# A change to a kernel

A Trainium2 kernel in Tile. Each change is traced through the code before it is run; then its result is given, and at the end why.

## The inputs

From the reference program:

~~~python
D_MODEL = 2048
BATCH = 1
SEQ = 256
DEPTH = 1
GRID_W = 64
CTX_LEN = 256
EPS = 1e-6
MLA_HEADS = 8
MLA_Q_RANK = 512
MLA_KV_RANK = 512
MLA_NOPE = 128
MLA_ROPE = 64
MLA_V = 128
MLA_QK = MLA_NOPE + MLA_ROPE
MLA_SCALE = MLA_QK ** -0.5
ROPE_THETA = 10000.0
ATTN_BLOCK = 128
SGU_WIDTH = 512
SGU_GROUPS = 4
SGU_GROUP_DIM = SGU_WIDTH // SGU_GROUPS
SGU_CHUNK = 128
GLA_HEADS = 4
GLA_DK = 64
GLA_DV = 128
GLA_GATE_RANK = 16
GLA_GATE_NORM = 16.0
GLA_CHUNK = 64
MIX_WIDTH = MLA_HEADS * MLA_V + SGU_WIDTH + GLA_HEADS * GLA_DV
IN_SPLITS = (MLA_Q_RANK, MLA_KV_RANK, MLA_ROPE,
             SGU_WIDTH, SGU_WIDTH,
             GLA_HEADS * GLA_DK, GLA_HEADS * GLA_DK,
             GLA_HEADS * GLA_DV, GLA_HEADS * GLA_DV,
             GLA_GATE_RANK, GLA_GATE_RANK)
D_IN = sum(IN_SPLITS)
MOE_GROUPS = 4
MOE_PER_GROUP = 4
MOE_EXPERTS = MOE_GROUPS * MOE_PER_GROUP
MOE_TOPK = 2
D_EXPERT = 1024
kernel_name = 'hybrid_mla_sgu_gla_hmoe_dit'
~~~

The reference program's inputs, by name, type and shape:

~~~text
x: float32 [1, 256, 2048]
c: float32 [1, 2048]
ctx: float32 [1, 256, 2048]
c_ctx: float32 [2048]
norm1_g: float32 [1, 2048]
norm2_g: float32 [1, 2048]
ada_w: float32 [1, 2048, 12288]
ada_b: float32 [1, 12288]
w_in: float32 [1, 2048, 3680]
mla_q_norm: float32 [1, 512]
mla_w_uq: float32 [1, 512, 1536]
mla_kv_norm: float32 [1, 512]
mla_w_ukv: float32 [1, 512, 2048]
mla_q_gain: float32 [1, 192]
mla_k_gain: float32 [1, 192]
sgu_norm: float32 [1, 4, 128]
sgu_w: float32 [1, 4, 128, 128]
sgu_b: float32 [1, 4, 128]
gla_wg_f: float32 [1, 16, 256]
gla_bg_f: float32 [1, 256]
gla_wg_b: float32 [1, 16, 256]
gla_bg_b: float32 [1, 256]
gla_out_norm: float32 [1, 128]
w_out: float32 [1, 2048, 2048]
moe_w_group: float32 [1, 2048, 4]
moe_b_group: float32 [1, 4]
moe_w_expert: float32 [1, 2048, 16]
moe_b_expert: float32 [1, 16]
moe_w1: float32 [1, 16, 2048, 1024]
moe_w3: float32 [1, 16, 2048, 1024]
moe_w2: float32 [1, 16, 1024, 2048]
~~~

## The kernel

This version passes the check below. Parts that the changes do not touch are left out, as marked.

~~~python
import math
from contextlib import ExitStack, nullcontext
import numpy as np
import concourse.bass as bass
import concourse.tile as tile
from concourse import mybir
from concourse.masks import make_identity
F32 = mybir.dt.float32
F32R = mybir.dt.float32r
I32 = mybir.dt.int32
U8 = mybir.dt.uint8
AF = mybir.ActivationFunctionType
OP = mybir.AluOpType
AX = mybir.AxisListType
PSUM = bass.MemoryType.PSUM
D = 2048
KT = 16
SEQ = 256
EPS = 1e-6
HEADS = 8
NQ = 4
KQ = KT // NQ
# ... lines 23 to 67 left out
def merge(*lists):
    items = []
    for li, l in enumerate(lists):
        for i, f in enumerate(l):
            items.append(((i + 0.5) / len(l), li, i, f))
# ... lines 73 to 77 left out
def pairs(rows):
    return rows.rearrange("p (c q i) -> p c i q", q=128, i=2)
class Kern:
# ... lines 81 to 83 left out
        self.tc, self.nc, self.T, self.out = tc, tc.nc, T, out
        self.tables = None
        self.es = ExitStack()
    def pool(self, **kw):
        if kw.get("space") is None:
            kw["reuse_waits"] = "tile"
        return self.tc.tile_pool(**kw)
    def bank(self, tag, bufs, parts=128, cols=512):
        t = self.ps.tile([128, 512], F32, name="ps" + tag, tag="ps" + tag, bufs=bufs)
# ... lines 93 to 97 left out
    def C(self):
        return self.bank("C", 2)
    def split(self, hi, lo, src):
        self.nc.scalar.activation(hi, src, AF.Copy)
        self.nc.vector.tensor_tensor(lo, src, hi, op=OP.subtract)
    def split_scaled(self, hi, lo, src, col):
        c = self.col[:, col:col + 1]
        self.nc.scalar.activation(hi, src, AF.Copy, scale=c)
        self.nc.vector.scalar_tensor_tensor(lo, src, c, hi, op0=OP.mult, op1=OP.subtract)
    def exp(self, *a, **kw):
        with self.tc.issue_after(self.tables.ins) if self.tables else nullcontext():
            self.last_exp = self.nc.scalar.activation(*a, **kw)
    def rstd(self, pool, ssq, n, w, name):
# ... lines 111 to 116 left out
        self.exp(y, t, AF.Exp, scale=-0.5)
# ... lines 118 to 122 left out
    def part(self, src, cols, k0, nk, pools=None):
        nc = self.nc
        n = nk * sum(c[1] - c[0] for c in cols)
        raw = self.rawp.tile([128, 1024], F32, name="raw", tag="raw")
        hip, lop = pools or (self.hip, self.lop)
        hi = hip.tile([128, 1024], F32R, name="hi", tag="hi")
        lo = lop.tile([128, 1024], F32R, name="lo", tag="lo")
        v = lambda a: a[:, :n].rearrange("p (k c) -> p k c", k=nk)
        o = 0
        for c0, c1 in cols:
            self.last_load = nc.sync.dma_start(v(raw)[:, :, o:o + c1 - c0],
                              src[k0 * 128:(k0 + nk) * 128, c0:c1].rearrange("(k p) c -> p k c", p=128))
            o += c1 - c0
        self.split(hi[:, :n], lo[:, :n], raw[:, :n])
        return v(hi), v(lo)
    def stream(self, src, c0, c1, k0, nk, pools=None):
        per = max(1, 1024 // (c1 - c0))
        hs, ls = [], []
        for k in range(0, nk, per):
            n = min(per, nk - k)
            h, l = self.part(src, [(c0, c1)], k0 + k, n, pools)
            hs += [h[:, i] for i in range(n)]
            ls += [l[:, i] for i in range(n)]
        return hs, ls
    def setup(self):
        nc, tc, T = self.nc, self.tc, self.T
        P = self.es.enter_context
        self.cp = P(self.pool(name="const", bufs=1))
        self.ps = P(self.pool(name="ps", bufs=1, space=PSUM))
        self.cw_dram = P(self.pool(name="dram", bufs=1, space=bass.MemoryType.DRAM)).tile([128, 2, 16], F32, name="cw_dram")
        cp = self.cp
        self.ident = cp.tile([128, 128], F32, name="ident")
        make_identity(nc, self.ident)
        self.ones = cp.tile([128, 128], F32, name="ones")
        nc.gpsimd.memset(self.ones, 1.0)
        self.sc = cp.tile([128, 32], F32, name="sc")
        self.cw = cp.tile([128, 2, 16], F32, name="cw")
        self.mod2 = cp.tile([128, 2, KT], F32, name="mod2")
        nc.scalar.preload_act_table_set(LN_EXP_SET)
    def front_pools(self, es):
        P = es.enter_context
        tc = self.tc
        self.rawp = P(self.pool(name="raw", bufs=6))
        self.hip = P(self.pool(name="hi", bufs=3))
        self.lop = P(self.pool(name="lo", bufs=3))
        self.maccp = P(self.pool(name="macc", bufs=1))
        self.zB = P(self.pool(name="zB", bufs=1))
    def phase1(self):
        nc, tc, T = self.nc, self.tc, self.T
        zA = self.xz.tile([128, 2, D], F32, name="zA", tag="z").rearrange("p a c -> p (a c)")
        self.zxA = zA[:, :2 * X_A].rearrange("p (t c) -> p t c", t=2)
        self.swT = zA[:, 2 * X_A + 1152:2 * X_A + 1664].rearrange("p (g c) -> p g c", g=4)
        self.zcA = zA[:, 2 * X_A:2 * X_A + 1152].rearrange("p (t c) -> p t c", t=2)
        self.zxB = self.zB.tile([128, 2, ZB], F32, name="zxB", tag="zb")
        self.zR_guard = self.pool(name="zR", bufs=1, side="right")
        self.zR = self.zR_guard.__enter__()
        self.zxR = self.zR.tile([128, 2, ZO], F32, name="zxR")
        with ExitStack() as ph, ExitStack() as p1:
            zC = ph.enter_context(self.pool(name="zC", bufs=1, side="right"))
# ... lines 182 to 188 stand in the diff
            wrow = self.zxB[0:24, 0, 1024:1280]
            r256 = lambda a: a.rearrange("(k p) -> k p", p=256)
            r128 = lambda a: a.rearrange("(k p) -> k p", p=128)
            nc.sync.dma_start(crow[0:16], r128(T["c"][0]))
            nc.scalar.dma_start(crow[16:32], r128(T["c_ctx"]))
            self.xs = [self.hp.tile([128, 4, 1024], F32, name="xs0", tag="h3"), ip.tile([128, 4, 1024], F32, name="xs1")]
            self.h_new = lambda q: (ip if q == 0 else self.hp).tile([128, 2, KQ, 512], F32R, name=f"hT{q}", tag=f"h{q}")
            nc.scalar.dma_start(vrow[0:16], r128(T["norm1_g"][0]))
            nc.scalar.dma_start(vrow[16:48], r128(T["ada_b"][0, 0:4096]))
            nc.scalar.dma_start(vrow[48:52], r128(T["mla_q_norm"][0]))
            nc.scalar.dma_start(vrow[52:56], r128(T["mla_kv_norm"][0]))
            nc.scalar.dma_start(vrow[56:57], T["mla_q_gain"][0:1, 0:128])
# ... lines 201 to 203 left out
            nc.scalar.dma_start(wrow[8:24], r256(T["ada_b"][0, 3 * D:5 * D]))
            col = self.col = self.cp.tile([128, 139], F32, name="col")
            for row, n, parts in ((crow, 32, ((0, 0, 32),)), (vrow, 59, ((0, 32, 56), (56, 104, 2), (58, 138, 1)))):
                vps = self.B()
                nc.tensor.transpose(vps[:, :n], row, self.ident[:n, :n])
                for a, c0, m in parts:
                    nc.vector.tensor_copy(col[:, c0:c0 + m], vps[:, a:a + m])
            vps = self.B()
            for i in range(2):
                nc.tensor.transpose(vps[:, i * 24:(i + 1) * 24], wrow.rearrange("r (q i) -> r i q", i=2)[:, i], self.ident[:24, :24])
            for i in range(2):
                nc.vector.tensor_copy(col[:, 88:104].rearrange("p (c i) -> p i c", i=2)[:, i], vps[:, i * 24:i * 24 + 8])
                nc.vector.tensor_copy(col[:, 106:138].rearrange("p (c i) -> p i c", i=2)[:, i], vps[:, i * 24 + 8:i * 24 + 24])
            e = sp.tile([128, 32], F32, name="sil_e")
            nc.scalar.activation(e, self.col[:, 0:32], AF.Exp, scale=-1.0)
# ... lines 219 to 228 stand in the diff
                def f():
                    src = (T["x"] if i < 2 else T["ctx"])[0, (i % 2) * 128:(i % 2 + 1) * 128, :]
                    for u in range(2):
                        nc.sync.dma_start(self.xs[u][:, i], src[:, u * 1024:(u + 1) * 1024])
                    for u in range(2):
                        nc.scalar.activation(self.zxB[:, u, :1024], self.xs[u][:, i], AF.Square, accum_out=ssq[:, u, i:i + 1])
                return f
            def scale(u):
                def f():
                    if u == 0:
                        nc.vector.tensor_tensor(ssq[:, 0], ssq[:, 0], ssq[:, 1], op=OP.add)
                        self.r1 = self.rstd(sp, ssq[:, 0], D, 4, "rs1")
# ... lines 241 to 252 stand in the diff
                rest += merge(l, late) + p
                late = h
            weave(win[1:], rest + late)
            p1.close()
            with ExitStack() as pg:
                kp = pg.enter_context(self.pool(name="gk", bufs=1, side="right"))
                wp = pg.enter_context(self.pool(name="gw", bufs=1, side="right"))
                gla = self.gla_steps(kp, wp)
                w1, w2, w3 = ([f for c in self.CH[i] for f in self.w_in_steps(4, KT, c)] for i in range(3))
                for f in w1[:4]:
                    f()
                nq = len(self.w_in_steps(4, KT, self.CH[0][2]))
                gla[0]()
                consts = self.mixer_consts(wp)
                weave(w1[4:-nq], self.fills())
                consts()
                weave(w1[-nq:] + w2, gla[1:self.NG], self.fills())
                weave(w3, gla[self.NG:], self.fills(), [lambda: self.latents(wp)])
    def ada1(self, f0, nf):
# ... lines 272 to 328 stand in the diff
                full = self.sp.tile([128, 512], F32, name="hfull", bufs=2)
                md = st["md"]
                for v in range(2):
# ... lines 332 to 343 stand in the diff
          [([(1088, 1600)], ("zxB", ZU), None), ([(1600, 2112)], ("zxB", ZV), None), ([(3136, 3648)], ("zxB", ZR), None)]]
    def w_in_steps(self, k0, k1, chunk):
        nc = self.nc
        cols, xd, cd = chunk
        w = sum(c[1] - c[0] for c in cols)
        nt = 4 if cd else 2
        per = 4 if w <= 256 else (3 if w <= 341 else 2)
        acc = []
        def part(kk):
            def f():
                if kk == k0:
                    acc.extend(self.A() for _ in range(nt))
                n = min(per, k1 - kk)
                wh, wl = self.part(self.T["w_in"][0], cols, kk, n)
                for t in range(nt):
                    for p in range(3):
                        ww = wl if p == 2 else wh
                        for k in range(n):
                            q, j = divmod(kk + k, KQ)
                            xw = self.hT[q][1 if p == 1 else 0]
                            nc.tensor.matmul(acc[t][:, :w], xw[:, j, t * 128:(t + 1) * 128], ww[:, k],
                                             start=(kk == k0 and p == 0 and k == 0),
                                             stop=(kk + n == k1 and p == 2 and k == n - 1))
                    if kk + n == k1:
                        name, c = xd if t < 2 else cd
                        dst = getattr(self, name)[:, t % 2, c:c + w]
                        if k0 == 0:
                            nc.scalar.activation(dst, acc[t][:, :w], AF.Copy)
# ... lines 372 to 374 left out
        return [part(kk) for kk in range(k0, k1, per)]
    def ada2_steps(self, sec, acc_fn, fin, bias):
        nc = self.nc
        T = self.T
        st = {}
        def step(h, k):
            def f():
                c0 = sec * D + h * 1024
                if k == 0:
                    st["acc"] = acc_fn(h)
                raw = self.rawp.tile([128, 1024], F32, name="raw", tag="raw")
                nc.sync.dma_start(raw, T["ada_w"][0, k * 128:(k + 1) * 128, c0:c0 + 1024])
                a = st["acc"]
                if k == 0 and not bias:
                    i = nc.vector.tensor_scalar(a, raw, self.sc[:, k:k + 1], None, op0=OP.mult)
                else:
                    i = nc.vector.scalar_tensor_tensor(a, raw, self.sc[:, k:k + 1], a, op0=OP.mult, op1=OP.add)
                if k == KT - 1:
                    fin(a, h)
            return f
        return [step(h, k) for h in range(2) for k in range(KT)]
    def row_fin(self, acc, h, bank=None):
        nc = self.nc
        for j in range(2):
# ... lines 399 to 401 left out
            nc.scalar.activation(acc[:, s], a, AF.Copy)
    def col_fin(self, which):
        def f(acc, h):
            nc = self.nc
            a = self.B()
            for k in range(8):
                nc.tensor.matmul(a[:, k:k + 1], pairs(acc)[:, k // 2, k % 2], self.ones[:, 0:1], start=True, stop=True,
                                 skip_group_check=True)
            s = slice(8 * h, 8 * h + 8)
            m = self.mod2[:, which, s]
            c0 = 106 + 16 * which + 8 * h
            nc.vector.tensor_tensor(m, a[:, :8], self.col[:, c0:c0 + 8], op=OP.add)
# ... lines 414 to 416 left out
    def bias_row(self, pool, name, sec):
        r = pool.tile([128, D], F32, name=name)
        self.nc.gpsimd.memset(r, 0.0)
        self.nc.gpsimd.dma_start(r[0:1], self.T["ada_b"][0:1, sec * D:(sec + 1) * D])
        return r
    def make_fills(self):
        def row(name):
            return lambda h: getattr(self, name)[:, h * 1024:(h + 1) * 1024]
        acc = lambda h: self.maccp.tile([128, 1024], F32, name="macc", tag="macc")
# ... lines 426 to 430 left out
        self.fill = [[steps.pop(0) for _ in range(n)] for n in self.PLAN] + [steps]
# ... lines 432 to 435 left out
    def mixer_consts(self, wp):
        nc = self.nc
        T = self.T
# ... lines 439 to 448 left out
        def turn():
            tp = self.B()
            for g in range(4):
                nc.tensor.transpose(tp[:, g * 128:(g + 1) * 128], sw[:, g], self.ident)
            nc.vector.tensor_copy(self.swT.rearrange("p a b -> p (a b)"), tp)
            bt = self.B()
            nc.tensor.transpose(bt[:, :4], sb, self.ident[:4, :4])
# ... lines 456 to 462 left out
    def sgu_steps(self, kp, wp):
# ... lines 464 to 466 left out
        def acts():
            z = [self.zxB[:, t, ZU:ZU + 1024] for t in range(2)], [self.zxB[:, t, ZR:ZR + 512] for t in range(2)]
            last = self.last_exp
            for zs, fn in zip(z, (AF.Gelu_apprx_tanh, AF.Silu)):
                for zz in zs:
                    with self.tc.issue_after(last.ins):
                        last = nc.scalar.activation(zz, zz, fn)
            with self.tc.issue_after(last.ins):
                self.tables = nc.scalar.preload_act_table_set(LN_EXP_SET)
        def norm():
# ... lines 477 to 482 left out
            for i in range(8):
                nc.scalar.activation(z[i], z[i], AF.Copy, scale=r[:, i:i + 1])
# ... lines 485 to 487 left out
        def gate(g):
            def f():
                p = self.C()
# ... lines 491 to 497 left out
    def to_mix(self, kt, z, c0, col=None):
        tp = self.B()
        for t in range(2):
            self.nc.tensor.transpose(tp[:, t * 128:(t + 1) * 128], z[:, t, c0:c0 + 128], self.ident)
        self.mix_put(kt, tp[:, :256], col)
    def mix_put(self, kt, ps, col=None):
        hi, lo = (a[:, kt % 8] for a in self.mix[kt // 8])
        if col is None:
            self.split(hi, lo, ps)
        else:
            self.split_scaled(hi, lo, ps, col)
    def gla_steps(self, kp, wp):
        nc = self.nc
        T = self.T
        st = {}
        Q0, K0, V0, G0 = ZQ, ZK, ZL, ZG
        def prep():
# ... lines 515 to 526 left out
            nc.gpsimd.tensor_copy(sel[:, LV], self.ident)
            wg = kp.tile([33, 4, 2, 64], F32, name="wg")
            nc.gpsimd.memset(wg, 0.0)
            for d, (w, b) in enumerate((("gla_wg_f", "gla_bg_f"), ("gla_wg_b", "gla_bg_b"))):
# ... lines 531 to 533 left out
            st["S"] = [kp.tile([128, 4, 128], F32, name=f"S{i}") for i in range(2)]
        def low_rank():
# ... lines 536 to 539 left out
            for t in range(2):
                nc.tensor.transpose(tp[:32, t * 128:(t + 1) * 128], self.zxR[:, t, G0:G0 + 32], self.ident)
                nc.tensor.transpose(tp[:32, (2 + t) * 128:(3 + t) * 128], self.zcB[:, t, CG:CG + 32], self.ident)
            nc.vector.tensor_copy(zg[:32, 1:], tp[:32])
            st.update(zg=zg)
        def logsig(out, ps, n):
            a = wp.tile([128, 512], F32, name="ls_a", tag="s2", bufs=2)
            nc.scalar.activation(a[:, :n], ps, AF.Abs)
            self.exp(a[:, :n], a[:, :n], AF.Exp, scale=-1.0)
            self.exp(a[:, :n], a[:, :n], AF.Ln, bias=1.0)
            nc.vector.scalar_tensor_tensor(out, ps, 0.0, a[:, :n], op0=OP.min, op1=OP.subtract)
        wgf = lambda: st["wg"].rearrange("p h d e -> p (h d e)")
        def gates(t):
            p = self.C()
# ... lines 554 to 557 left out
        def kstate(t, g, k, extra):
            p = self.C()
            p4 = p.rearrange("p (h d e) -> p h d e", h=4, d=2)
            ke = wp.tile([128, 4, 2, 64], F32, name="ke")
            for d in range(2):
                seq = [(st["tri"][:, 2 + d], g)]
                if extra is not None and extra[0] == d:
                    seq.append((self.ones, extra[1]))
                for i, (m, gg) in enumerate(seq):
                    nc.tensor.matmul(p4[:, :, d], m, gg[:, :, d], start=(i == 0), stop=(i == len(seq) - 1),
                                     skip_group_check=True)
            self.exp(ke.rearrange("p h d e -> p (h d e)"), p, AF.Exp, scale=1.0 / 16)
# ... lines 570 to 573 left out
        def ctx_state():
            g = [gates(2), gates(3)]
            S = [st["S"][i].rearrange("p h e -> p (h e)") for i in range(2)]
            for t in range(2):
                ke = kstate(2 + t, g[t], self.zcB[:, t, CK:CK + 256], (t, g[1 - t]))
                p = self.B()
                for h in range(4):
                    nc.tensor.matmul(p[:, h * 128:(h + 1) * 128], ke[:, h].rearrange("p d e -> p (d e)"),
                                     self.zcB[:, t, CL + h * 128:CL + (h + 1) * 128], start=True, stop=True,
                                     skip_group_check=True)
                if t == 0:
                    nc.scalar.activation(S[0], p, AF.Copy)
                else:
                    nc.vector.tensor_tensor(S[0], S[0], p, op=OP.add)
                    nc.scalar.activation(S[1], S[0], AF.Copy)
        def states():
            for t in range(2):
                g = st["g", t] = gates(t)
                tt = self.B()
                for h in range(4):
                    nc.tensor.matmul(tt[:, h:h + 1], g[:, h].rearrange("p d e -> p (d e)"), self.ones[:, 0:1],
                                     start=True, stop=True, skip_group_check=True)
                tot = wp.tile([128, 4], F32, name="tot", bufs=2)
                self.exp(tot, tt[:, :4], AF.Exp, scale=1.0 / 16)
                ke = kstate(t, g, self.zxR[:, t, K0:K0 + 256], None)
                p = self.B()
                for h in range(4):
                    nc.tensor.matmul(p[:, h * 128:(h + 1) * 128], ke[:, h].rearrange("p d e -> p (d e)"),
                                     self.zxB[:, t, V0 + h * 128:V0 + (h + 1) * 128], start=True, stop=True, skip_group_check=True)
# ... lines 603 to 607 left out
        def tile_in(t):
            def f():
                g = st["g", t]
                p = self.C()
                nc.tensor.matmul(p, st["zg"][:, t * 128:(t + 1) * 128], wgf(), start=True, stop=True)
                gs = wp.tile([128, 4, 2, 64], F32, name="gs", tag="s2", bufs=2)
                logsig(gs.rearrange("p h d e -> p (h d e)"), p, 512)
                nc.scalar.activation(gs[:, :, 0], g[:, :, 0], AF.Copy)
# ... lines 616 to 618 left out
                self.split(fl(gh), fl(gl), gs.rearrange("p h d e -> p (h d e)"))
                st["gs", t] = gh, gl
                pb = self.C()
                p4 = pb.rearrange("p (h d e) -> p h d e", h=4, d=2)
                for d in range(2):
                    nc.tensor.matmul(p4[:, :, d], st["tri"][:, d], g[:, :, d], start=True, stop=True, skip_group_check=True)
                qe = wp.tile([128, 4, 2, 64], F32, name="qe", tag="s2", bufs=2)
                self.exp(qe.rearrange("p h d e -> p (h d e)"), pb, AF.Exp, scale=1.0 / 16)
# ... lines 627 to 631 left out
                for h in range(4):
                    nc.tensor.transpose(tp[:, h * 128:(h + 1) * 128], qe[:, h].rearrange("p d e -> p (d e)"), self.ident)
                qeT = wp.tile([128, 4, 128], F32, name="qeT")
                nc.scalar.activation(fl(qeT), tp, AF.Copy)
                st["qeT", t] = qeT
                for nm, c0 in (("k2", K0), ("q2", Q0)):
                    z = self.zxR[:, t, c0:c0 + 256].rearrange("p (h e) -> p h e", h=4)
                    d2 = wp.tile([128, 4, 2, 64], F32, name="dup", tag="s2", bufs=2)
                    for d in range(2):
                        nc.scalar.activation(d2[:, :, d], z, AF.Copy)
                    tp = self.B()
                    for h in range(4):
                        nc.tensor.transpose(tp[:, h * 128:(h + 1) * 128], d2[:, h].rearrange("p d e -> p (d e)"), self.ident)
                    r = wp.tile([128, 4, 128], F32, name=nm)
                    nc.scalar.activation(fl(r), tp, AF.Copy)
                    st[nm, t] = r
            return f
        def intra(t, h):
            def f():
                gs, k2, q2 = st["gs", t], st["k2", t][:, h], st["q2", t][:, h]
                if h == 0:
                    st["at"] = wp.tile([128, 4, 128], F32, name="at")
# ... lines 654 to 657 left out
                for c0, c1 in ((0, 512), (512, 896)):
                    e = self.C()
                    nc.tensor.matmul(e[:, :c1 - c0], gs[0][:, h], lev[:, c0:c1], start=True, stop=False)
                    nc.tensor.matmul(e[:, :c1 - c0], gs[1][:, h], lev[:, c0:c1], start=False, stop=True)
                    self.exp(Wf[:, c0:c1], e[:, :c1 - c0], AF.Exp, scale=1.0 / 16)
                qw = wp.tile([128, LV, 128], F32, name="qw")
                nc.vector.tensor_tensor(qw, W, st["qm"], op=OP.mult)
                nc.vector.tensor_tensor(qw, qw, q2[:, None, :].to_broadcast([128, LV, 128]), op=OP.mult)
                nc.vector.tensor_tensor(W, W, k2[:, None, :].to_broadcast([128, LV, 128]), op=OP.mult)
                for half in range(2):
                    a = self.C()
                    for i in range(4):
                        l = half * 4 + i
                        kk, qq = (W[:, l], qw[:, l]) if l < LV else (k2, q2)
                        nc.tensor.matmul(a[:, i * 128:(i + 1) * 128], kk, qq, start=True, stop=True, skip_group_check=True)
                    for i in range(4):
                        l = half * 4 + i
                        if l == 0:
                            nc.scalar.activation(at[:, h], a[:, 0:128], AF.Copy)
                        else:
                            nc.vector.copy_predicated(at[:, h], st["sel"][:, l], a[:, i * 128:(i + 1) * 128])
                if h == 3:
                    o = self.B()
                    S = st["S"][t]
                    for hh in range(4):
                        oo = o[:, hh * 128:(hh + 1) * 128]
                        nc.tensor.matmul(oo, at[:, hh], self.zxB[:, t, V0 + hh * 128:V0 + (hh + 1) * 128],
                                         start=True, stop=False, skip_group_check=True)
                        nc.tensor.matmul(oo, st["qeT", t][:, hh], S[:, hh], start=False, stop=True, skip_group_check=True)
                    nc.scalar.activation(self.zxR[:, t, Q0:Q0 + 512], o, AF.Copy)
            return f
        return [prep, low_rank, ctx_state, states] + [f for t in range(2) for f in [tile_in(t)] + [intra(t, h) for h in range(4)]]
    def gla_fin(self, wp):
        nc = self.nc
        def fin(t):
            def f():
# ... lines 694 to 699 left out
                for h in range(4):
                    oh = o[:, h * 128:(h + 1) * 128]
                    nc.scalar.activation(oh, oh, AF.Copy, scale=r[:, h:h + 1])
# ... lines 703 to 705 left out
    def latents(self, wp):
# ... lines 707 to 711 left out
        for i, z in enumerate(src):
            scr = wp.tile([128, 512], F32, name="l_scr", tag="s2", bufs=2)
            nc.scalar.activation(scr, z, AF.Square, accum_out=ssq[:, i:i + 1])
        r = self.rstd(wp, ssq, 512, 6, "l_r")
        for i, z in enumerate(src):
            nc.vector.tensor_scalar(z, z, r[:, i:i + 1], None, op0=OP.mult)
    def mla_steps(self, lp, wp):
        nc = self.nc
        T = self.T
        st = {}
        def prep():
# ... lines 723 to 734 left out
            nc.vector.tensor_tensor(kr, kr, gk[:, None, :].to_broadcast([128, 4, 64]), op=OP.mult)
# ... lines 736 to 738 left out
        def turn(nm, k):
            zs, c0, n = {"cq": (self.lat[:2], 80, 256), "ckv": (self.lat[2:], 84, 512)}[nm]
            def f():
# ... lines 742 to 744 left out
                for i, z in enumerate(zs):
                    nc.tensor.transpose(tp[:, i * 128:(i + 1) * 128], z[:, k * 128:(k + 1) * 128], self.ident)
                hi, lo = st[nm]
                self.split_scaled(hi[:, k], lo[:, k], tp[:, :n], c0 + k)
            return f
        def rot(pe, cs, n):
# ... lines 751 to 754 left out
            for u in range(2):
                nc.vector.tensor_tensor(bv[:, :, :, u], pv[:, :, :, 1 - u], sv[:, :, :, u].to_broadcast([128, n, 2, 16]), op=OP.mult)
            nc.vector.tensor_tensor(pe, pe, cs[:, 0:1].to_broadcast([128, n, 64]), op=OP.mult)
            nc.vector.tensor_tensor(pe, pe, b, op=OP.add)
        def queries(j):
            def mm():
                wh, wl = self.stream(T["mla_w_uq"][0], j * 384, (j + 1) * 384, 0, 4)
                hi, lo = st["cq"]
                ssq = wp.tile([128, 2, 2], F32, name="q_ssq", bufs=2)
                qg = wp.tile([128, 2, 2, 192], F32, name="qg")
                for t in range(2):
                    a = self.A()
                    i = 0
                    for xw, ww in ((hi, wh), (lo, wh), (hi, wl)):
# ... lines 769 to 772 left out
                    nc.scalar.activation(qg[:, t], av, AF.Copy)
# ... lines 774 to 777 left out
            def post():
# ... lines 779 to 786 left out
                for h in range(2):
                    for t in range(2):
                        o = h * 256 + t * 128
                        nc.tensor.transpose(tp[:, o:o + 128], qg[:, t, h, 0:128], self.ident)
                nc.scalar.activation(qT.rearrange("p h t -> p (h t)"), tp, AF.Copy, scale=self.col[:, 104:105])
# ... lines 792 to 795 left out
                for t in range(2):
                    nc.tensor.transpose(tp[:, t * 128:(t + 1) * 128], pe[:, t].rearrange("p h e -> p (h e)"), self.ident)
                nc.scalar.activation(qp, tp[:, :256], AF.Copy)
                st["qT", j], st["qp", j] = qT, qp
            return mm, post
        def keys(j):
            def mm():
                wh, wl = self.stream(T["mla_w_ukv"][0], j * 512, (j + 1) * 512, 0, 4)
                hi, lo = st["ckv"]
# ... lines 805 to 807 left out
                for t in range(4):
                    a = self.A()
                    i = 0
                    for xw, ww in ((hi, wh), (lo, wh), (hi, wl)):
# ... lines 812 to 815 left out
                    nc.scalar.activation(kn[:, t], av[:, :, 0], AF.Copy)
                    nc.scalar.activation(vv[:, t], av[:, :, 1], AF.Copy)
# ... lines 818 to 821 left out
            def post():
                kn, vv, ssq = st.pop(("k", j))
                nc.vector.tensor_tensor(ssq, ssq, st["pe_ssq"][:, :, None].to_broadcast([128, 4, 2]), op=OP.add)
                r = self.rstd(wp, ssq.rearrange("p t h -> p (t h)"), 192, 8, "k_r")
                k8 = kn.rearrange("p t h e -> p (t h) e")
                nc.vector.tensor_tensor(k8, k8, r[:, :, None].to_broadcast([128, 8, 128]), op=OP.mult)
                kpe = wp.tile([128, 4, 2, 64], F32, name="kpe")
                nc.vector.tensor_tensor(kpe, st["kr"][:, :, None, :].to_broadcast([128, 4, 2, 64]),
                                        r.rearrange("p (t h) -> p t h", t=4)[:, :, :, None].to_broadcast([128, 4, 2, 64]), op=OP.mult)
                kT = wp.tile([128, 2, 512], F32, name="kT", bufs=2)
                for h in range(2):
                    tp = self.B()
                    for t in range(4):
                        nc.tensor.transpose(tp[:, t * 128:(t + 1) * 128], kn[:, t, h], self.ident)
                    nc.scalar.activation(kT[:, h], tp, AF.Copy, scale=self.col[:, 105:106])
                kp = wp.tile([128, 512], F32, name="kp", bufs=2)
                tp = self.B()
                for t in range(4):
                    nc.tensor.transpose(tp[:, t * 128:(t + 1) * 128], kpe[:, t].rearrange("p h e -> p (h e)"), self.ident)
                nc.scalar.activation(kp, tp, AF.Copy)
                st["kT", j], st["kp", j], st["v", j] = kT, kp, vv
            return mm, post
        def attend(j, h):
            def f():
# ... lines 846 to 848 left out
                for t in range(2):
                    ts = slice(t * 128, (t + 1) * 128)
                    s = self.C()
# ... lines 852 to 858 left out
                    self.exp(p, s, AF.Exp, scale=r, bias=mx[:, 1:2], accum_out=mx[:, 2:3])
                    nc.vector.reciprocal(mx[:, 0:1], mx[:, 2:3])
                    nc.scalar.activation(p, p, AF.Copy, scale=mx[:, 0:1])
                    tp = self.B()
                    for k in range(4):
                        nc.tensor.transpose(tp[:, k * 128:(k + 1) * 128], p[:, k * 128:(k + 1) * 128], self.ident)
                    nc.scalar.activation(PT[:, :, ts], tp.rearrange("p (k q) -> p k q", k=4), AF.Copy)
# ... lines 866 to 872 left out
    def phase3(self):
        with ExitStack() as p3:
            lp = p3.enter_context(self.pool(name="lp", bufs=1, side="right"))
            wp = p3.enter_context(self.pool(name="lw", bufs=1, side="right"))
# ... lines 877 to 880 left out
            side = sgu[1:] + self.gla_fin(wp) + mx + my
# ... lines 882 to 884 left out
            weave([qs[0][0]] + tk + [qs[0][1], prep, ks[0][0], ks[0][1]], side, self.fills())
            self.x1 = self.xz.tile([128, 2, D], F32, name="x1", tag="z")
# ... lines 887 to 892 left out
    def out_part(self, j, half, c):
        nc = self.nc
        def f():
# ... lines 896 to 898 left out
            wh, wl = self.part(self.T["w_out"][0], [(j * 512, (j + 1) * 512)], half * 8 + c * 2, 2)
            hi, lo = self.mix[half]
            for t in range(2):
                for p, (xw, ww) in enumerate(((hi, wh), (lo, wh), (hi, wl))):
# ... lines 903 to 906 left out
    def out_first(self, j):
        return lambda: [self.nc.scalar.activation(self.x1[:, t, j * 512:(j + 1) * 512], self.oacc[j, 1][t], AF.Copy) for t in range(2)]
    def phase4(self, wp, kp, keep):
        nc = self.nc
        T = self.T
# ... lines 912 to 930 left out
        def load(j):
            def f():
                old[j] = self.rawp.tile([128, 1024], F32, name="raw", tag="raw").rearrange("p (t c) -> p t c", t=2)
                nc.sync.dma_start(old[j], T["x"][0, :, j * 512:(j + 1) * 512].rearrange("(t p) c -> p t c", p=128))
            return f
# ... lines 936 to 940 left out
        def rows(j):
            cs = slice(j * 512, (j + 1) * 512)
            for t in range(2):
                z, a = x1[:, t, cs], self.oacc[j, 0][t]
                if j < 3:
                    TT(z, a, z, op=OP.add)
                    TT(z, z, self.gate1[:, cs], op=OP.mult)
                    TT(z, z, old[j][:, t], op=OP.add)
                else:
                    g = wp.tile([128, 512], F32, name="wo_t", tag="t2", bufs=3)
                    TT(g, a, self.gate1[:, cs], op=OP.mult)
                    TT(z, z, g, op=OP.add)
            xT = []
            for t in range(2):
                scr = wp.tile([128, 512], F32, name="wo_s", tag="t2", bufs=3)
                nc.scalar.activation(scr, x1[:, t, cs], AF.Square, accum_out=ssq[:, t, j:j + 1])
                tp = self.C()
                for k in range(4):
                    nc.tensor.transpose(tp[:, k * 128:(k + 1) * 128], pairs(x1[:, t, cs])[:, k // 2, k % 2], self.ident)
                xT.append(wp.tile([128, 4, 128], F32, name="x1T", bufs=2))
                nc.scalar.activation(xT[t].rearrange("p a b -> p (a b)"), tp, AF.Copy)
            return xT
# ... lines 963 to 989 left out
        last = [self.out_part(3, 0, c) for c in range(4)]
# ... lines 991 to 995 left out
        s2 = kp.tile([128, 2], F32, name="x1_s2")
        nc.vector.tensor_reduce(s2, ssq, axis=AX.X, op=OP.add)
# ... lines 998 to 1015 left out
        self.earlier = keep.tile([128, 4, 4], F32, name="earlier")
        nc.gpsimd.iota(self.earlier, pattern=[[1, 4], [-1, 4]], base=0, channel_multiplier=0, allow_small_or_imprecise_dtypes=True)
        nc.vector.tensor_scalar(self.earlier, self.earlier, 0.0, None, op0=OP.is_gt)
        self.onesr = keep.tile([128, 128], F32R, name="onesr")
        nc.gpsimd.tensor_copy(self.onesr, self.ones)
        self.before = keep.tile([128, 128], F32R, name="before")
    def route(self, lg, kp, keep):
# ... lines 1023 to 1034 left out
        one = new([2, 5, 4], "one")
        nc.vector.tensor_scalar(one, rank, 0.0, None, op0=OP.is_equal)
# ... lines 1037 to 1052 left out
        two = new([2, 5, 4], "two")
        nc.vector.tensor_scalar(two, rank, 1.0, None, op0=OP.is_equal)
        TT(d, two, one, op=OP.subtract)
# ... lines 1056 to 1072 left out
        for t in range(2):
            cw = self.cw[:, t].rearrange("p (g e) -> p g e", g=4)
# ... lines 1075 to 1094 left out
    def up_rows(self, w, ex, c):
        raw = self.chunk().rearrange("p (i f) -> p i f", i=2)
        self.fetch(raw, self.T[w][0, ex, c * 256:(c + 1) * 256, :].rearrange("(p i) f -> p i f", i=2))
        return raw
    def down_rows(self, ex, f):
        raw = self.chunk()
        self.fetch(raw, self.T["moe_w2"][0, ex, f * 128:(f + 1) * 128, :])
        return raw
    def down_cols(self, ex, f, c0, n):
        raw = self.chunk().rearrange("p (a c) -> p a c", a=2)
# ... lines 1105 to 1108 left out
    def moe(self, keep, es):
        nc, tc, T = self.nc, self.tc, self.T
# ... lines 1111 to 1114 left out
        self.mraw.append((4, P(self.pool(name="mraw2", bufs=4))))
        slots, tid, none = self.slots, self.tid, self.none
        TT = nc.vector.tensor_tensor
        st, scat = {}, []
# ... lines 1119 to 1126 left out
        def gather(g, k4):
# ... lines 1128 to 1130 left out
            for k2 in range(2):
                p = self.B()
                for i in range(2):
# ... lines 1134 to 1138 left out
                    act_op(st["xT", g][:, k].rearrange("p e s -> p (e s)"), pi, AF.Identity,
                           scale=self.mod2[:, 1, k:k + 1], bias=self.mod2[:, 0, k:k + 1])
        def marks(g):
            S = st["S"] = wp.tile([128, 2, 4, 2, CAP], F32, name="S")
# ... lines 1143 to 1148 left out
        def places(g):
# ... lines 1150 to 1167 left out
            for j in range(4):
                st["idx"].append(wp.tile([128, 1], I32, name=f"idx{j}"))
# ... lines 1170 to 1177 left out
        def up(x, cs):
# ... lines 1179 to 1181 left out
            for c in cs:
                raws = [self.ahead.pop(0) if self.ahead else self.up_rows(w, x, c) for w in ("moe_w1", "moe_w3")]
# ... lines 1184 to 1206 left out
        def down(x):
            Z = st["Z"] = [self.A() for _ in range(4)]
            st["zs"] = wp.tile([128, D], F32, name="zs")
            for f in range(0, 8, 2):
                raws = [self.down_rows(x, f + a) for a in range(2)]
# ... lines 1212 to 1216 left out
        def down_last(x):
            Z = st["Z"] = [self.A() for _ in range(4)]
            st["zs"] = wp.tile([128, D], F32, name="zs")
            for half in range(2):
                for f in range(0, 8, 2):
                    raw = self.down_cols(x, f, half * 1024, 512 if half and f == 6 else 1024)
# ... lines 1223 to 1272 left out
    def dense(self):
        nc, tc, T = self.nc, self.tc, self.T
        x1 = self.x1
        fl = nc.values_load(self.flag[0:1, 0:1], min_val=0, max_val=1)
        with tc.If(fl > 0), ExitStack() as es:
# ... lines 1278 to 1280 left out
            hT = kp.tile([128, KT, SEQ], F32, name="d_hT")
            Y = kp.tile([128, 2, D], F32, name="d_Y")
            for t in range(2):
# ... lines 1284 to 1286 left out
                for k in range(KT):
                    tp = self.B()
                    nc.tensor.transpose(tp[:, :128], pairs(xr)[:, k // 2, k % 2], self.ident)
                    nc.scalar.activation(hT[:, k, t * 128:(t + 1) * 128], tp[:, :128], AF.Identity,
                                         scale=self.mod2[:, 1, k:k + 1], bias=self.mod2[:, 0, k:k + 1])
            with tc.For_i(0, 16, 1) as e:
                cw = wp.tile([128, 2, 1], F32, name="d_cw")
# ... lines 1294 to 1362 left out
    arrays, T = {}, {}
    for n, a in feed.items():
        arrays[f"in_{n}_dram"] = a
        T[n] = nc.dram_tensor(f"in_{n}_dram", a.shape, mybir.dt.from_np(a.dtype), kind="ExternalInput").ap()
# ... lines 1367 to 1371 left out
~~~

## The check

Each version is built for the chip and then run in the instruction-level simulator with its race detector on. The run must end, and the outputs must be finite and agree with the reference within bounds. A version can fail by a data race, a semaphore race, a deadlock, NaN or inf, wrong values, a read of memory that it has not written, or a refusal by the build. The simulator fills memory that was never written with NaN and refuses most reads of bytes that still belong to an earlier tile. Tile gives a tile its slot at its first write; tiles of one tag take their slots in the order in which the code first writes them, while other ready work may be reordered; a deadlock over slots is found when the kernel is built. The race detector takes semaphore waits and drains, with what follows from them, as order. Queue order serves between TensorE's matmuls and transposes, except in the row-tile case below; on another engine it does not order a compute instruction's write after an earlier compute instruction's read, whatever the distance. It also counts as data races, when nothing orders them, two engines on one PSUM bank and 32-partition quadrant, reads included; two matmuls from different row tiles of one tiling mode into one bank and quadrant; and two Pool instructions in which different Q7 cores both read or both write the same 16 partitions, the cores being counted from each operand's start partition. A wait on an engine's compute instruction covers its earlier compute instructions. Most reads of SBUF or PSUM bytes last written under another tensor's name are refused, padding included.

## Change 1, to the kernel above

~~~diff
--- before.py
+++ after.py
@@ -182,7 +182,7 @@
             self.zcB = zC.tile([128, 2, CB], F32, name="zcB")
             self.hp = ph.enter_context(self.pool(name="hT", bufs=1, side="right"))
             ip = p1.enter_context(self.pool(name="in", bufs=1, side="right"))
-            self.adap = [p1.enter_context(self.pool(name=n, bufs=2, side="right")) for n in ("ahi", "alo")]
+            self.adap = p1.enter_context(self.pool(name="araw", bufs=4, side="right"))
             sp = self.sp = p1.enter_context(self.pool(name="st", bufs=1, side="right"))
             crow = ip.tile([32, 128], F32, name="crow")
             vrow = ip.tile([59, 128], F32, name="vrow")
@@ -219,10 +219,6 @@
             nc.vector.tensor_scalar(e, e, 1.0, None, op0=OP.add)
             nc.vector.reciprocal(e, e)
             nc.vector.tensor_tensor(self.sc, e, self.col[:, 0:32], op=OP.mult)
-            self.c4 = self.cp.tile([128, KT, 2, 2], F32R, name="c4")
-            scv = self.sc.rearrange("p (v k) -> p k v", v=2)
-            nc.scalar.activation(self.c4[:, :, :, 0], scv, AF.Copy)
-            nc.vector.tensor_tensor(self.c4[:, :, :, 1], scv, self.c4[:, :, :, 0], op=OP.subtract)
             self.hT = {}
             ssq = sp.tile([128, 2, 4], F32, name="ssq")
             def rows(i):
@@ -241,12 +237,12 @@
                     for i in range(4):
                         nc.vector.tensor_scalar(self.xs[u][:, i], self.xs[u][:, i], self.r1[:, i:i + 1], None, op0=OP.mult)
                 return f
-            units = [self.ada1(*u) for u in ((0, 2), (2, 2), (4, 4), (8, 4), (12, 4))]
+            units = [self.ada1(*u) for u in ((0, 2), (2, 2), (4, 4), (8, 8))]
             (l0, p0, h0), (l1, p1_, h1) = units[:2]
             chunks = [c for l in self.CH for c in l]
             chunks = [chunks[1], chunks[0]] + chunks[2:]
             win = [f for c in chunks for f in self.w_in_steps(0, 4, c)]
-            for f in [rows(i) for i in range(4)] + l0[:2] + [scale(0)] + l0[2:] + p0 + h0 + win[:1] + l1 + p1_ + h1 + [scale(1)]:
+            for f in [rows(i) for i in range(4)] + l0[:1] + [scale(0)] + l0[1:] + p0 + h0 + win[:1] + l1 + p1_ + h1 + [scale(1)]:
                 f()
             rest, late = [], []
             for l, p, h in units[2:]:
@@ -272,57 +268,60 @@
         nc = self.nc
         T = self.T
         st = {}
-        cw = nf * 128
-        q, j0 = divmod(f0, KQ)
-        whole = (f0 == 0, False)
-        rows = [2 if w else 4 for w in whole]
+        cw = min(nf * 128, 512)
+        nb = nf * 128 // cw
+        per = 1024 // (cw * nb)
         scv = self.sc.rearrange("p (v k) -> p k v", v=2)
-        def load(sec, k0):
+        place = lambda sec, b: (sec, 64 * b) if nb == 2 else (0, 64 * sec)
+        def load(k0):
             def f():
                 if k0 == 0:
-                    st[sec] = self.C()
-                c0 = sec * D + f0 * 128
-                if whole[sec]:
-                    raw = self.rawp.tile([128, 4, cw], F32, name="raw", tag="raw")
-                    nc.sync.dma_start(raw, T["ada_w"][0, k0 * 128:(k0 + 4) * 128, c0:c0 + cw].rearrange("(k p) c -> p k c", p=128))
-                    for k in range(4):
-                        nc.tensor.matmul(st[sec][:2, :cw], scv[:, k0 + k], raw[:, k], start=(k0 + k == 0), stop=(k0 + k == KT - 1))
-                    return
-                h, l = self.stream(T["ada_w"][0], c0, c0 + cw, k0, 4, self.adap)
-                for part, w in enumerate((h, l)):
-                    for k in range(4):
-                        nc.tensor.matmul(st[sec][:4, :cw], self.c4[:, k0 + k].rearrange("p a b -> p (a b)"),
-                                         w[k], start=(k0 + k == 0 and part == 0),
-                                         stop=(k0 + k == KT - 1 and part == 1))
+                    st["ps"] = [self.C() for _ in range(nb)]
+                raws = []
+                for sec in (1, 0):
+                    raw = self.adap.tile([128, per, nb * cw], F32, name="araw", tag="araw")
+                    c0 = sec * D + f0 * 128
+                    self.last_load = nc.sync.dma_start(raw, T["ada_w"][0, k0 * 128:(k0 + per) * 128, c0:c0 + nb * cw].rearrange("(k p) c -> p k c", p=128))
+                    raws.append((sec, raw))
+                todo = [(k, sec, b, raw) for k in range(per) for sec, raw in raws for b in range(nb)]
+                last = None
+                for k, sec, b, raw in todo:
+                    i, o = place(sec, b)
+                    with self.tc.issue_after(last.ins) if last else nullcontext():
+                        last = nc.tensor.matmul(st["ps"][i][o:o + 2, :cw], scv[:, k0 + k], raw[:, k, b * cw:(b + 1) * cw],
+                                                start=(k0 + k == 0), stop=(k0 + k == KT - 1), skip_group_check=True)
             return f
         def copies():
-            s4 = self.maccp.tile([128, 1024], F32, name="macc", tag="macc")
-            st["s4"] = [s4[:rows[i], i * cw:(i + 1) * cw] for i in range(2)]
+            st["s2"] = {}
             for sec in range(2):
-                nc.scalar.activation(st["s4"][sec], st[sec][:rows[sec], :cw], AF.Copy)
+                if sec == 0 or nb == 2:
+                    s2 = self.adap.tile([128, 1024], F32, name="araw", tag="araw")[:2].rearrange("p (i c) -> p i c", i=2)
+                for b in range(nb):
+                    i, o = place(sec, b)
+                    st["s2"][sec, b] = s2[:, b if nb == 2 else sec, :cw]
+                    nc.scalar.activation(st["s2"][sec, b], st["ps"][i][o:o + 2, :cw], AF.Copy)
         def cols():
             cps = self.B()
-            md = self.sp.tile([128, 2, KQ, 2], F32, name="md", bufs=2)[:, :, :nf]
+            md = self.sp.tile([128, 2, 8, 2], F32, name="md", bufs=2)[:, :, :nf]
             for sec in range(2):
-                n = rows[sec]
                 for j in range(nf):
-                    o = sec * 16 + j * n
-                    nc.tensor.transpose(cps[:, o:o + n], st["s4"][sec][:, j * 128:(j + 1) * 128], self.ident[:n, :n])
-                cv = cps[:, sec * 16:sec * 16 + nf * n].rearrange("p (k v a) -> p k v a", k=nf, v=2)
+                    c = sec * 16 + j * 2
+                    b, jj = divmod(j * 128, cw)
+                    nc.tensor.transpose(cps[:, c:c + 2], st["s2"][sec, b][:, jj:jj + 128], self.ident[:2, :2])
+                cv = cps[:, sec * 16:sec * 16 + nf * 2].rearrange("p (k v) -> p k v", v=2)
                 b = self.col[:, 48 + 16 * sec + f0:48 + 16 * sec + f0 + nf]
-                nc.vector.tensor_tensor(md[:, sec], cv[:, :, :, 0], b[:, :, None].to_broadcast([128, nf, 2]), op=OP.add)
-                if not whole[sec]:
-                    nc.vector.tensor_tensor(md[:, sec], md[:, sec], cv[:, :, :, 1], op=OP.add)
+                nc.vector.tensor_tensor(md[:, sec], cv, b[:, :, None].to_broadcast([128, nf, 2]), op=OP.add)
             g = self.col[:, 32 + f0:32 + f0 + nf]
             nc.vector.scalar_tensor_tensor(md[:, 1], md[:, 1], 1.0, g[:, :, None].to_broadcast([128, nf, 2]),
                                            op0=OP.add, op1=OP.mult)
             st["md"] = md
-            if j0 == 0:
-                h = self.h_new(q)
-                self.hT[q] = (h[:, 0], h[:, 1])
         def hcol(j):
             def f():
                 k = f0 + j
+                q, kq = divmod(k, KQ)
+                if kq == 0:
+                    h = self.h_new(q)
+                    self.hT[q] = (h[:, 0], h[:, 1])
                 tp = self.B()
                 for i in range(4):
                     nc.tensor.transpose(tp[:, i * 128:(i + 1) * 128], self.xs[k // 8][:, i, k % 8 * 128:(k % 8 + 1) * 128], self.ident)
@@ -332,12 +331,9 @@
                     nc.scalar.activation(full[:, v * 256:(v + 1) * 256], tp[:, v * 256:(v + 1) * 256], AF.Identity,
                                          scale=md[:, 1, j, v:v + 1], bias=md[:, 0, j, v:v + 1])
                 hi, lo = self.hT[q]
-                self.split(hi[:, j0 + j], lo[:, j0 + j], full)
+                self.split(hi[:, kq], lo[:, kq], full)
             return f
-        out = []
-        for k0 in range(0, KT, 4):
-            out += [load(1, k0), load(0, k0)]
-        return out, [copies, cols], [hcol(j) for j in range(nf)]
+        return [load(k0) for k0 in range(0, KT, per)], [copies, cols], [hcol(j) for j in range(nf)]
     CH = [[([(2368, 2624), (3648, 3680)], ("zxR", ZK), ("zcB", CK)), ([(2624, 3136)], ("zxB", ZL), ("zcB", CL)),
            ([(2112, 2368)], ("zxR", ZQ), None)],
           [([(0, 512)], ("zxA", 0), None), ([(512, 800)], ("zxA", 512), ("zcA", 0)), ([(800, 1088)], ("zxA", 800), ("zcA", 288))],
~~~

### Trace

1. The diff, hunk by hunk.
- Hunk 1: pools "ahi" and "alo" (2 bufs each) become one pool "araw" with 4 bufs, right side.
- Hunk 2: tile `c4` and its two writers are removed.
- Hunk 3: units become (0,2), (2,2), (4,4), (8,8); `scale(0)` moves after `l0[:1]`.
- Hunk 4: `ada1` loads both sections per step into tag "araw"; fp32 matmuls write rows 0:2 and 64:66 of tag "psC" banks; `copies` writes `s2` in tag "araw"; `md` grows to [128,2,8,2]; `h_new` moves into `hcol`.
- Hunk 5: `split` indexes `kq`; the load list steps by `per`.

2. Sizes per unit.
- (0,2) and (2,2): cw 256, nb 1, per 4, raw [128,4,256], 4 steps.
- (4,4): cw 512, nb 1, per 2, raw [128,2,512], 8 steps.
- (8,8): cw 512, nb 2, per 1, raw [128,1,1024], 16 steps.
Every raw is 4096 bytes per partition. The new pool is 4 × 4 KiB = 16 KiB; the old pair was 2 × 2 × 4 KiB = 16 KiB. `md` goes from 64 to 128 bytes per buffer, and `c4` (256 bytes) leaves. Last load of (8,8): k0 = 15, rows 1920:2048; sec 1 columns 3072:4096, sec 0 columns 1024:2048. All lie in range.

3. Do two groups in one bank clear each other's bits? For nb 1, `place` gives sec 0 → (0, 0) and sec 1 → (0, 64). At k0 = 0, k = 0 the order is sec 1 with start, then sec 0 with start. The Trainium skill, "PSUM — Partial Sum Buffer", states that a first matmul clears bits over the bank only on the 32-partition quadrants it writes, and that groups in different quadrants are independent. It warns that different partitions of one quadrant are not independent. Rows 0:2 are quadrant 0 and rows 64:66 are quadrant 2, so the warning is not met. For nb 2, bank `sec` holds b = 0 at row 0 and b = 1 at row 64: the same split. Each group has start at k = 0 and stop at k = 15; at k = 8 all four add onto bits set by their own earlier writes. `start=(k0 + k == 0)` with `64 * sec` or `64 * b` closes this.

4. Operands of the new matmul. lhsT `scv[:, k0 + k]` is [128,2] fp32, the operand of the old whole path. rhs is fp32, at most 512 columns, one bank. The output starts at partition 0 or 64; the Trainium skill, "TensorE: Matmul & The Clock Gate", gives 0/32/64/96 as column tile starts taken from the output's partition. Both operands start at SBUF partition 0 with K = 128, so all these matmuls share one row tile and the row-tile conflict cannot arise among them. `sc` is written by `tensor_tensor(self.sc, e, ...)` before any load. `issue_after` chains matmuls in code order, so it adds no cycle; the first of each step uses `nullcontext()`.

5. `copies` reads `st["ps"][i][o:o + 2, :cw]`, exactly the rows and columns that step 3 wrote. The sec 1 copy for nb 1 reads PSUM partitions 64:66 and writes SBUF partitions 0:2. Is a shift of start partition legal on ScalarE? The Trainium skill, "SBUF — State Buffer", describes each operand as having its own start address with one channel count per instruction; both starts are quadrant starts and the count is 2 on each side. That fits the encoding; on a further builder check for ScalarE the Trainium skill does not say. Bank conflict: both copies are ScalarE, they read quadrants whose groups have ended, and the tile's dependencies make them wait on TensorE. The next `self.C()` tile in that slot is written only after release by these reads.

6. Slots of tag "araw", 4 bufs. Unit (0,2): step 0 takes two slots, step 4 the other two, step 8 reuses the first two after the matmuls of step 0. Then `s2` takes one slot, first written by ScalarE after the k = 15 matmuls, and is freed by the transposes in `cols`. `p` is [copies, cols] and follows `l` directly: `l0[1:] + p0`, `l1 + p1_`, `merge(l, late) + p`. At most one `s2` is live for nb 1, two for nb 2 (`if sec == 0 or nb == 2`). For (8,8): raws 15/sec 1 and 15/sec 0 hold two slots, and both are freed by matmuls that need no `s2`. Two `s2` tiles then fit in 4 slots. No holder waits on a later tile of the tag.

7. Slots of tag "psC", 2 bufs. The old code held two C tiles per unit; the new holds one, or two for (8,8). When (8,8) opens, (4,4)'s bank has been freed by its `copies`, earlier in code. The items merged between, `hcol`, use `self.B()`; the woven `win` steps use `self.A()`. No third C tile is asked for while both are held.

8. Who writes the bytes of `s2` that `cols` reads? nb 1: `s2[:, sec, :cw]` is written and read as `[:, jj:jj + 128]` with jj < cw. nb 2: j = 5 gives b = 1, jj = 128, inside `s2[:, 1, :512]`, which is features (8+5)·128 onward of that section. The unwritten half for cw 256 is never read. Columns of `cps`: sec 1, j = 7 gives c = 30:32; sec 0 spans 0:16, sec 1 spans 16:32, no overlap. `cv` is [128, nf, 2] in (k, v) order, matching `c = sec * 16 + j * 2`. Bias for (8,8): sec 0 columns 56:64, sec 1 72:80; gain 40:48. `b` is reused as a name, but `divmod` resets it before each use.

9. Values. The old split path summed hi and lo rows; the new matmul gives the full fp32 product in 2 rows, so dropping the `cv[:, :, :, 1]` add is consistent. The uses of `c4` and `self.adap` as a pair that are printed all sit in the removed lines; `last_load` still gets a DMA.

10. `hT` and `xs` timing. k = 0, 4, 8, 12 allocate q = 0..3; unit (2,2) has kq = 2, 3 and reuses `hT[0]`. For q = 3 the tag is "h3", shared with `xs0` in a 1-buf pool. `xs0` is last read at `hcol` k = 7 (`xs[k // 8]`) in `late` of (4,4), merged into (8,8)'s loads; hT3 is first written at k = 12 in the final `late`. Those readers come earlier and need nothing from hT3. `scale(0)` precedes h0 and `scale(1)` precedes k = 8. `md` has 2 bufs: md of (8,8) takes the slot of (2,2), whose readers h1 ended earlier; md of (4,4) stays live until its `hcol` steps finish. `win` uses k-tiles 0..3, so only `hT[0]`, complete after h1; `win[:1]` covers kk 0..1 of the 512-wide chunk (per 2), written by h0.

11. Weighing. No step led to a certain fault. The open points are builder refusals: the output at partition 64 and the shifted ScalarE copy, both within the printed rules. The riskiest new access is the second group's start in a shared bank, closed by `place`, whose `64 * sec` and `64 * b` put the two groups in quadrants 0 and 2. The version is expected to pass.

Verdict before the run: it passes the check (chance of passing: 77 in 100).

### Result

The version passed the check.

## Why change 1 passed

A near version failed with a data race:

~~~text
PsumBankConflict: PSUM bank conflict (core 0): PE WRITE(psB_1018) and the earlier PE WRITE(psB_1018) both use PSUM bank 0, partitions 0-31, and nothing orders them: the earlier instruction is PE instruction #480 and engine PE is only synchronized with PE instructions through #476. PSUM collision: two Tensor Engine matmuls from different row tiles (stationary operands at SBUF partitions 0 and 64, tiling mode 32x128) write the same PSUM bank quadrant (partitions 0-127 and 0-127) without ordering. The PE array runs different row tiles of one tiling mode concurrently; on trn2 this is NRT error 1004 (PSUM_COLLISION) at 4 or more fp32 columns per matmul and silently wrong sums at 1-2 columns.
[cut]
~~~

From that version to this one:

~~~diff
--- before.py
+++ after.py
@@ -294,9 +294,10 @@
         def copies():
             st["s2"] = {}
-            s2 = self.maccp.tile([128, 1024], F32, name="macc", tag="macc")[:66].rearrange("p (i c) -> p i c", i=2)
             for sec in range(2):
+                if sec == 0 or nb == 2:
+                    s2 = self.adap.tile([128, 1024], F32, name="araw", tag="araw")[:2].rearrange("p (i c) -> p i c", i=2)
                 for b in range(nb):
                     i, o = place(sec, b)
-                    st["s2"][sec, b] = s2[o:o + 2, i, :cw]
+                    st["s2"][sec, b] = s2[:, b if nb == 2 else sec, :cw]
                     nc.scalar.activation(st["s2"][sec, b], st["ps"][i][o:o + 2, :cw], AF.Copy)
         def cols():
@@ -307,6 +308,5 @@
                     c = sec * 16 + j * 2
                     b, jj = divmod(j * 128, cw)
-                    o = place(sec, b)[1]
-                    nc.tensor.transpose(cps[:, c:c + 2], st["s2"][sec, b][:, jj:jj + 128], self.ident[o:o + 2, o:o + 2])
+                    nc.tensor.transpose(cps[:, c:c + 2], st["s2"][sec, b][:, jj:jj + 128], self.ident[:2, :2])
                 cv = cps[:, sec * 16:sec * 16 + nf * 2].rearrange("p (k v) -> p k v", v=2)
                 b = self.col[:, 48 + 16 * sec + f0:48 + 16 * sec + f0 + nf]
~~~

The weak place is `cols`, where all transposes of a unit write one `cps` bank over 128 partitions, two columns each. The message states the rule: matmuls from different row tiles of one tiling mode may not write one bank quadrant unordered. The Trainium skill, "PSUM — Partial Sum Buffer", agrees.

The near version kept each result on the partitions that `place` gave it, `s2[o:o + 2, i, :cw]`, and transposed it with `self.ident[o:o + 2, o:o + 2]`. With `o` at 0 or 64, the operands start at SBUF partitions 0 and 64, as the message says of `psB_1018`. The pair is likely in unit (8,8): a b = 0 transpose (#480) and a following b = 1 transpose of the same section. Disjoint columns do not separate them, and queue order does not count across row tiles.

This version cuts `s2` with `[:2]`, so the ScalarE copy moves PSUM rows 64:66 down to partitions 0:2, and every transpose uses `self.ident[:2, :2]`. That leaves one row tile, where queue order serves. For nb 2, four 512-column blocks on those two partitions need two tiles, which `if sec == 0 or nb == 2` supplies. Before the change, `s4[:rows[i], ...]` also started at partition 0.

On a chip, both sources give silently wrong results at 1-2 columns; not run.

The trace in hindsight. The forecast was right, but the trace missed the real risk. Step 4 tested row tiles only for the `load` matmuls; step 8 checked `cps` columns and never the transposes' row tile. Step 5 came nearest: it noted the copy from partitions 64:66 to 0:2, but asked only whether that was legal. Step 11 named `place` as the closing line, where the near run points to `[:2]` and `self.ident[:2, :2]`.



Steps 7 and 10 rested on left-out lines: `A`, `B`, the end of `merge`, and `weave`. The result settles that the build accepts the output at partition 64 and the shifted ScalarE copy; it settles nothing about the chip.

To carry over. When a change packs results at different partition starts, follow them to the matmuls or transposes with few contraction rows that read them next. Check that those of one tiling mode writing one PSUM bank and quadrant take their operands from one row tile, or are separated by a wait or an explicit drain.
